# Two-layer hybrid block: neighborhood attention, grouped-query attention and a bidirectional scan

A Trainium2 kernel in Tile, and a series of changes to it. Each change is traced through the code, then its result is given.

Each of `L = 2` layers projects a normalised input, held as a high part `hh` and a low part `hl`, through TensorE matmuls into PSUM tags `S`, `PT` and `sm`. The results feed neighborhood attention `na()`, grouped-query attention `gqa()` and a scan `ssd()`; the attention queries and keys, the gate `z` and the residual input pass through DRAM tiles. `interleave` advances the generators in turn, so attention, scan and the modulation matmuls of `extra()` mix in one code order. Almost every tile comes from a tag with a fixed number of slots, for the tags in the lists `XT`, `HT` and `GT` counted in `BUFS`, and tags serve different purposes at different times. Tile draws all data dependencies between engines and DMA queues, and a tile waits for a slot until an earlier tile of its tag has had its last access.

## The inputs

The reference program's inputs, by name, type and shape:

~~~text
x: float32 [1, 512, 1024]
c: float32 [1, 1024]
ctx: float32 [1, 256, 1024]
c_ctx: float32 [1024]
mod_w: float32 [2, 1024, 6144]
mod_b: float32 [2, 6144]
norm_attn_w: float32 [2, 1024]
norm_ffn_w: float32 [2, 1024]
w_in: float32 [2, 1024, 2832]
na_rpb: float32 [2, 4, 15, 31]
ssd_conv_w: float32 [2, 5, 1024]
ssd_conv_b: float32 [2, 1024]
ssd_dt_bias: float32 [2, 2, 8]
ssd_a_log: float32 [2, 2, 8]
ssd_d: float32 [2, 8]
ssd_norm_w: float32 [2, 512]
q_norm_w: float32 [2, 64]
k_norm_w: float32 [2, 64]
w_out: float32 [2, 1024, 1024]
ffn_w_gate: float32 [2, 1024, 2816]
ffn_w_up: float32 [2, 1024, 2816]
ffn_w_down: float32 [2, 2816, 1024]
final_norm_w: float32 [1024]
~~~

## The kernel

This version passes the check below. Parts that the changes do not touch are left out, as marked.

~~~python
import math
from contextlib import ExitStack
import concourse.bass as bass
import concourse.tile as tile
from concourse import mybir
from concourse._compat import with_exitstack
F32 = mybir.dt.float32
F32R = mybir.dt.float32r
AF = mybir.ActivationFunctionType
ALU = mybir.AluOpType
AX = mybir.AxisListType
P = 128
D = 1024
KB = 8
NX = 512
NC = 256
NT = NX + NC
NHID = 22
EPS = 1e-6
L = 2
@with_exitstack
def hybrid_kernel(ctx: ExitStack, tc: tile.TileContext, a, out, dbg=None):
    nc = tc.nc
    dbg = dbg or {}
    cst = ctx.enter_context(tc.tile_pool(name="cst", bufs=1))
    sb = ctx.enter_context(tc.tile_pool(name="sb", bufs=1))
    ps = ctx.enter_context(tc.tile_pool(name="ps", bufs=1, space=bass.MemoryType.PSUM))
    dr = ctx.enter_context(tc.tile_pool(name="dr", bufs=1, space=bass.MemoryType.DRAM))
    uid = [0]
    def nm(s):
        uid[0] += 1
        return f"{s}_{uid[0]}"
    def T(pool, tag, bufs, shape, dt=F32):
        return pool.tile(shape, dt, tag=tag, bufs=bufs, name=nm(tag))
    XT = ["KA", "KA", "KB", "KB", "QN", "QN", "QN", "QN"]
    HT = ["HY"] * 4 + ["HS"] * 4 + ["HZ"] * 4 + ["PHA"] * 2 + ["PHB"] * 2
    GT = ["GV"] * 2 + ["GX"] * 4 + ["GB"] * 2 + ["GT"] * 2 + ["GC"] * 2 + ["GK", "GR", "GR", "GR"]
    BUFS = {t: (XT + HT + GT).count(t) for t in XT + HT + GT}
    BUFS.update(XFB=2, YO=1, HD=1)
    def slot(tag, dt=F32, shape=(P, NT)):
        return T(sb, tag, BUFS[tag], list(shape), dt)
    def ma(shape=(P, 776), dt=F32):
        return T(sb, "MA", 2, list(shape), dt)
    def mb(shape=(P, 776), dt=F32):
        return T(sb, "MB", 2, list(shape), dt)
    def mc(shape, dt=F32):
        return T(sb, "MC", 1, list(shape), dt)
    def sa(shape=(P, 256), dt=F32):
        return T(sb, "SA", 2, list(shape), dt)
    def sb_(shape=(P, 256), dt=F32):
        return T(sb, "SB", 2, list(shape), dt)
    def tiny(n):
        if n <= 16:
            return T(sb, "tiny", 14, [P, n])
        return T(sb, "tiny36", 5, [P, n]) if n <= 36 else T(sb, "tiny96", 4, [P, n])
    def ps_s():
        return T(ps, "S", 2, [P, 1024])
    def ps_t():
        return T(ps, "PT", 2, [P, 512])
    def ps_sm():
        return T(ps, "sm", 2, [P, 512])
    class Split:
        def __init__(self):
            self.t = [ps_t(), None]
        def __getitem__(self, idx):
            c0, c1 = idx[1].start, idx[1].stop
            if c0 < 512:
                return self.t[0][:, c0:c1]
            if self.t[1] is None:
                self.t[1] = ps_sm()
            return self.t[1][:, c0 - 512 : c1 - 512]
    WB = {"wr": 2, "wh": 3, "wl": 3}
    V = nc.vector
    S = nc.scalar
    G = nc.gpsimd
    PE = nc.tensor
    POW = G
    c0 = cst.tile([P, 146], F32, name="c0", tag="c0")
    nc.sync.dma_start(c0, a["cpk0"])
    ident = c0[:, 0:P]
    cv = c0[:, P : P + 16]
    sel = c0[:, P + 16 : P + 18]
    ones = cst.tile([P, P], F32, name="ones", tag="ones")
    V.memset(ones, 1.0)
    mhalf = cst.tile([P, 64], F32, name="mhalf", tag="mhalf")
    V.memset(mhalf, -0.5)
    def load_consts():
        ncol = a["cpk1"].shape[1]
        c1 = cst.tile([P, ncol], F32, name="c1", tag="c1")
        nc.scalar.dma_start(c1, a["cpk1"])
        nrow = a["crow"].shape[1]
        c2 = cst.tile([P, nrow], F32, name="c2", tag="c2")
        nc.scalar.dma_start(c2, a["crow"].to_broadcast([P, nrow]))
        pos = [0, 0]
        def take(i, n):
            t = (c1, c2)[i][:, pos[i] : pos[i] + n]
            pos[i] += n
            return t
        r = {}
        for k in ("mod_b", "naw", "nfw", "convw", "convb", "ssdnw"):
            n = {"mod_b": 48, "naw": 8, "nfw": 8, "convw": 40, "convb": 8, "ssdnw": 4}[k]
            r[k] = [take(0, n) for _ in range(L)]
        r["masks"] = take(0, 4 * P)
        r["nam"] = take(0, 144)
        r["cosT"] = take(0, 256)
        r["sinT"] = take(0, 256)
        for k, n in (("dtb", 16), ("alog", 16), ("dsk", 8), ("qnw", 64), ("knw", 64)):
            r[k] = [take(1, n) for _ in range(L)]
        for l in range(L):
            V.tensor_scalar_mul(r["convw"][l], r["convw"][l], 0.5)
            V.tensor_scalar_mul(r["convb"][l], r["convb"][l], 0.5)
            V.tensor_scalar_mul(r["qnw"][l], r["qnw"][l], 0.125)
            S.activation(r["alog"][l], r["alog"][l], AF.Exp)
            V.tensor_scalar_mul(r["alog"][l], r["alog"][l], -1.0)
        return r
    cs = cst.tile([P, KB, 32], F32, name="cs", tag="cs")
    V.memset(cs, 0.0)
    sg0 = tiny(16)
    S.activation(sg0, cv, AF.Silu)
    V.tensor_copy(cs[:, :, 0:2], sg0.rearrange("p (k v) -> p k v", v=2))
    modT = [[None] * 12 for _ in range(L)]
    wtag = [0]
    def mod_loads(l, c, tags):
        w, k = [], 0
        for tag in tags:
            if tag in WB:
                wt, n = T(sb, tag, WB[tag], [P, 2, 512]), 2
            else:
                wt, n = T(sb, tag, BUFS[tag], [P, 1, 512]), 1
            src = a["mod_w"][l, k * P : (k + n) * P, c * 512 : (c + 1) * 512]
            nc.sync.dma_start(wt, src.rearrange("(k p) n -> p k n", p=P))
            w += [wt[:, i, :] for i in range(n)]
            k += n
        return w
    def mod_chunk(l, c, w=None):
        pm = ps_s()
        cc = T(sb, "cc", 1, [P, KB, 32])
        G.tensor_copy(out=cc, in_=cs)
        if w is None:
            w = mod_loads(l, c, [("wr", "wh", "wl")[(wtag[0] + i) % 3] for i in range(4)])
            wtag[0] += 4
        for k in range(KB):
            j = k % 4
            PE.matmul(
                pm[32 * j : 32 * j + 32, 0:512], lhsT=cc[:, k, :], rhs=w[k],
                start=(k < 4), stop=(k >= 4), tile_position=(0, 32 * j),
            )
        pt = pm[:, 512:520]
        for hf in range(2):
            ms = T(sb, "QF", 2, [P, 256])
            V.tensor_copy(ms, pm[:, hf * 256 : hf * 256 + 256])
            for s in range(2):
                o = 4 * hf + 2 * s
                PE.matmul(pt[:, o : o + 2], lhsT=ms[:, s * P : (s + 1) * P], rhs=sel, start=True, stop=True)
        m = cst.tile([P, 4, 2], F32, name=f"mod{l}_{c}", tag=f"mod{l}_{c}")
        V.tensor_tensor(
            m, pt.rearrange("p (s v) -> p s v", v=2),
            mod_b[l][:, 4 * c : 4 * c + 4].unsqueeze(2).to_broadcast([P, 4, 2]), ALU.add,
        )
        modT[l][c] = m
    def mod_ap(l, which, d, v):
        return modT[l][which * 2 + d // 4][:, d % 4, v : v + 1]
    def scale_tiles(l, which, nw):
        res = []
        for i in range(2):
            c = which * 2 + i
            t = cst.tile([P, 4, 2], F32, name=f"sc{l}_{c}", tag=f"sc{l}_{c}")
            V.scalar_tensor_tensor(
                t, modT[l][c], 1.0, nw[:, 4 * i : 4 * i + 4].unsqueeze(2).to_broadcast([P, 4, 2]),
                ALU.add, ALU.mult,
            )
            res.append(t)
        return res
    def rsqrt_small(ssq, n, inv):
        v = tiny(n)
        V.tensor_scalar(out=v, in0=ssq, scalar1=inv, scalar2=EPS, op0=ALU.mult, op1=ALU.add)
        return rsqrt(v, n)
    def rsqrt(v, n):
        y = tiny(n)
        POW.tensor_tensor(out=y, in0=v, in1=mhalf[:, 0:n], op=ALU.pow)
        t = tiny(n)
        V.scalar_tensor_tensor(t, y, -0.5, y, ALU.mult, ALU.mult)
        V.tensor_tensor(t, t, v, ALU.mult)
        r = tiny(n)
        V.scalar_tensor_tensor(r, t, 1.5, y, ALU.add, ALU.mult)
        return r
    def parts(ntok):
        return [(0, 0, NX)] + ([(1, NX, NT)] if ntok > NX else [])
    def split(hi, lo, src, scale=None):
        if scale is None:
            S.activation(hi, src, AF.Copy)
            V.tensor_tensor(lo, src, hi.bitcast(F32), ALU.subtract)
        else:
            S.activation(hi, src, AF.Copy, scale=scale)
            V.scalar_tensor_tensor(lo, src, scale, hi.bitcast(F32), ALU.mult, ALU.subtract)
    def h_tiles():
        return [slot(HT[d], F32R) for d in range(KB)], [slot(HT[8 + d], F32R) for d in range(KB)]
    def spread(rstd, n):
        pb = ps_sm()
        for tb in range(n // P):
            PE.matmul(
                pb[:, tb * P : (tb + 1) * P], lhsT=rstd[:, tb : tb + 1].to_broadcast([P, P]),
                rhs=ident, start=True, stop=True,
            )
        pbs = T(sb, "pr", 3, [P, NX])[:, 0:n]
        S.activation(pbs, pb[:, 0:n], AF.Copy)
        return pbs
# ... lines 208 to 223 left out
    def load_w(src, n):
        raw = T(sb, "wr", 2, [P, n])
        nc.sync.dma_start(raw, src)
        hi = T(sb, "wh", 3, [P, n], F32R)
        lo = T(sb, "wl", 3, [P, n], F32R)
        S.activation(hi, raw, AF.Copy)
        V.tensor_tensor(lo, raw, hi.bitcast(F32), ALU.subtract)
        return hi, lo
    def proj_ws(pt, wh, wl, xh, xl, nk, segs, ks=None):
        order = ks or list(range(nk))
        for k in order:
            w0 = wh[:, k * P : (k + 1) * P]
            w1 = wl[:, k * P : (k + 1) * P]
            for i, (w, xx) in enumerate(((w0, xh[k]), (w0, xl[k]), (w1, xh[k]))):
                for c0, c1 in segs:
                    PE.matmul(
                        pt[:, c0:c1], lhsT=w, rhs=xx[:, c0:c1],
                        start=(k == (0 if len(order) == 1 else order[0]) and i == 0),
                        stop=(k == (nk - 1 if len(order) == 1 else order[-1]) and i == 2),
                    )
    def proj_as(pt, ws, n, kper, xh, xl, t):
        for k in range(KB):
            wh, wl = ws[k // kper]
            o = (k % kper) * n
            h0, l0 = (z[k][:, t * P : (t + 1) * P] for z in (xh, xl))
            for i, (s, w) in enumerate(((h0, wh), (h0, wl), (l0, wh))):
                PE.matmul(
                    pt[:, 0:n], lhsT=s, rhs=w[:, o : o + n],
                    start=(k == 0 and i == 0), stop=(k == KB - 1 and i == 2),
                )
    def load_half(dst, src, r0, half, n):
        nc.sync.dma_start(dst[64 * half : 64 * half + 64, 0:n].bitcast(F32), src[r0 : r0 + 64, 0:n])
    def prep_q(src, r0, n):
        Q = slot("QN", F32R)
        for i in range(2):
            load_half(Q, src[i], r0, i, n)
        return Q
    def prep_k(src, r0):
        r = []
        for i in range(2):
            K = slot("KA" if i == 0 else "KB", F32R)
            for hf in range(2):
                load_half(K, src[i], r0, hf, NT)
            r.append(K)
        return r
    def attn(qk, V2, xk, kts, qcols, t2s, ydst):
        nkt = len(kts)
        nk = nkt * P
        nq = len(qcols) * P
        ng = (nkt + 2) // 3
        yt = sb_()
        for qi, q0 in enumerate(qcols):
            ph = [slot("PH" + "AB"[j], F32, (P, 6, P)) for j in range(2)]
            for j in range(2):
                Q, K1, K2 = qk[j]
                st = ps_s()
                o0 = 512 - (xk[1] - xk[0]) if xk else 512
                for i, K in enumerate((K1, K2)):
                    if xk:
                        PE.matmul(
                            st[:, o0:512], lhsT=Q[:, q0 : q0 + P], rhs=K[:, xk[0] : xk[1]],
                            start=(i == 0), stop=(i == 1),
                        )
                    PE.matmul(st[:, 512:768], lhsT=Q[:, q0 : q0 + P], rhs=K[:, 512:768], start=(i == 0), stop=(i == 1))
                m = tiny(8)
                if t2s is not None:
                    V.tensor_tensor_reduce(
                        out=st[:, o0:512], in0=st[:, o0:512], in1=t2s[j][qi], scale=1.0, scalar=-3.0e38,
                        op0=ALU.add, op1=ALU.max, accum_out=m[:, 0:1],
                    )
                    V.tensor_reduce(out=m[:, 1:2], in_=st[:, 512:768], op=ALU.max, axis=AX.X)
                    V.tensor_scalar(
                        out=m[:, 2:3], in0=m[:, 0:1], scalar1=m[:, 1:2], scalar2=-1.0, op0=ALU.max, op1=ALU.mult
                    )
                else:
                    V.tensor_reduce(out=m[:, 0:1], in_=st[:, o0:768], op=ALU.max, axis=AX.X)
                    V.tensor_scalar_mul(m[:, 2:3], m[:, 0:1], -1.0)
                pr = T(sb, "pr", 3, [P, nk])
                S.activation(pr, st[:, o0:768], AF.Exp, bias=m[:, 2:3], accum_out=m[:, 3:4])
                V.reciprocal(m[:, 4:5], m[:, 3:4])
                G.tensor_scalar(out=pr, in0=pr, scalar1=m[:, 4:5], scalar2=1.0, op0=ALU.mult, op1=ALU.mult)
                for i in range(ng):
                    n = min(3, nkt - 3 * i)
                    pt = ps_t()
                    for k in range(n):
                        kk = 3 * i + k
                        PE.transpose(pt[:, k * P : (k + 1) * P], pr[:, kk * P : (kk + 1) * P], ident)
                    ptv = pt[:, 0 : n * P].rearrange("p (k q) -> p k q", q=P)
                    dst = ph[j][:, 3 * i : 3 * i + n, :]
                    if i % 2 == 0:
                        S.activation(dst, ptv, AF.Copy)
                    else:
                        V.tensor_copy(dst, ptv)
            pv = ps_sm()
            for k in range(nkt):
                for j in range(2):
                    PE.matmul(
                        pv[64 * j : 64 * j + 64, 0:P], lhsT=V2(kts[k], j), rhs=ph[j][:, k, :],
                        start=(k == 0), stop=(k == nkt - 1), tile_position=(0, 64 * j),
                    )
            qs = slice(qi * P, (qi + 1) * P)
            if len(ydst.shape) == 3:
                yv = yt[:, 0:nq].rearrange("p (r c) -> p c r", r=8)[:, 16 * qi : 16 * qi + 16, :]
                S.activation(yv, pv[:, 0:P].rearrange("p (c r) -> p c r", r=8), AF.Copy)
            else:
                S.activation(yt[:, qs], pv[:, 0:P], AF.Copy)
        yv = yt[:, 0:nq]
        if len(ydst.shape) == 3:
            yv = yv.rearrange("p (r c) -> p r c", r=8)
        nc.scalar.dma_start(ydst, yv)
    xT = [slot(t) for t in XT]
    ssq0 = tiny(12)
    def load_tok(tb):
        src = a["x"][tb * P : (tb + 1) * P, :] if tb < 4 else a["ctx"][(tb - 4) * P : (tb - 3) * P, :]
        for hf in range(2):
            pt = (ps_t if hf == 0 else ps_sm)()
            xin = (ma if hf == 0 else mb)([P, 512])
            nc.sync.dma_start(xin, src[:, hf * 512 : hf * 512 + 512])
            for i in range(4):
                PE.transpose(pt[:, i * P : (i + 1) * P], xin[:, i * P : (i + 1) * P], ident)
            S.activation(xin, xin, AF.Square, accum_out=ssq0[:, 6 * hf + tb : 6 * hf + tb + 1])
            for i in range(4):
                d = 4 * hf + i
                if d % 2 == 0:
                    S.activation(xT[d][:, tb * P : (tb + 1) * P], pt[:, i * P : (i + 1) * P], AF.Copy)
                else:
                    V.tensor_copy(xT[d][:, tb * P : (tb + 1) * P], pt[:, i * P : (i + 1) * P])
    for tb in range(4):
        load_tok(tb)
    mw = [mod_loads(0, 0, GT[0:8]), mod_loads(0, 2, GT[8:16])]
    C = load_consts()
    mod_b, naw, nfw = C["mod_b"], C["naw"], C["nfw"]
    convb, ssdnw = C["convb"], C["ssdnw"]
    convw = [t.rearrange("p (b j) -> p b j", j=5) for t in C["convw"]]
    dtb, alog, dsk, qnw, knw = (C[k] for k in ("dtb", "alog", "dsk", "qnw", "knw"))
    mU, mL, mSL, mSU = (C["masks"][:, i * P : (i + 1) * P] for i in range(4))
# ... lines 360 to 373 left out
    mod_chunk(0, 3, mw[1])
    def interleave(*gens):
        total = max(n for n, _ in gens)
        pos = [0] * len(gens)
        for i in range(total):
            for k, (n, g_) in enumerate(gens):
                while pos[k] < n and pos[k] * total <= i * n:
                    next(g_, None)
                    pos[k] += 1
        for n, g_ in gens:
            for _ in g_:
                pass
    for l in range(L):
# ... lines 387 to 399 left out
        def wblk(i):
            return load_w(a["w_blk"][l, i].rearrange("p k c -> p (k c)"), 1024)
        def spill(pt, n, name, scale, perm):
            if perm:
                hi, lo = ma([P, NT], F32R), mb([P, NT], F32R)
            else:
                hi, lo = (T(sb, "pr", 3, [P, NT], F32R) for _ in range(2))
            if perm:
                pr_ = [(0, 512)] + ([(512, n)] if n > 512 else [])
            else:
                pr_ = [(0, n)]
            for c0, c1 in pr_:
                sv, hv, lv = pt[:, c0:c1], hi[:, c0:c1], lo[:, c0:c1]
                if perm and c0 == 0:
                    sv = sv.rearrange("p (r c) -> p c r", c=64)
                    hv, lv = (z.rearrange("p (c r) -> p c r", r=8) for z in (hv, lv))
                if scale == 1.0:
                    split(hv, lv, sv)
                else:
                    split(hv, lv, sv, scale)
            r = []
            for t in (hi, lo):
                d = dr.tile([P, NT], F32, name=nm(name), tag=nm(name))
                nc.scalar.dma_start(d[:, 0:n], t[:, 0:n].bitcast(F32))
                r.append(d)
            return r
        ws = [wblk(i) for i in range(2)]
        pts = [ps_s(), Split()]
        for seg in osegs:
            for k in range(KB):
                for w, pt in zip(ws, pts):
                    proj_ws(pt, w[0], w[1], hh, hl, KB, [seg], [k])
        for d in range(KB):
            t = dr.tile([P, NT], F32, name=nm("xsp"), tag=f"xsp{l}_{d}")
            nc.sync.dma_start(t[:, 0:ntok], xT[d][:, 0:ntok])
            xsp.append(t)
        nqk = [spill(pts[i], ntok, "nq", 0.125, True) for i in range(2)]
        for i in range(2, 4):
            w = wblk(i)
            pt = ps_s()
            proj_ws(pt, w[0], w[1], hh, hl, KB, asegs)
            nqk.append(spill(pt, NT, "nk", 1.0, True))
        Vn = []
        for b in range(2):
            w = wblk(4 + b)
            pt = ps_s()
            proj_ws(pt, w[0], w[1], hh, hl, KB, asegs)
            t = mb([P, NT])
            S.activation(
                t[:, 0:512].rearrange("p (c r) -> p c r", r=8), pt[:, 0:512].rearrange("p (r c) -> p c r", c=64),
# ... lines 450 to 459 left out
        ydr = [dr.tile([P, NT], F32, name=nm("ydr"), tag=nm("ydr")) for _ in range(4)]
        nhalf = 2 if last else 3
        def na_bias(h, half):
            t2 = slot("GR", F32, (P, 2, 48, 8))
            rp = a["rpb"][l, h]
            for i in range(2):
                r0 = 32 - 16 * (half + i)
                nc.sync.dma_start(t2[:, i], rp[:, r0 : r0 + 48, :])
            G.tensor_tensor(
                out=t2, in0=t2, in1=nam[:, half : half + 2].unsqueeze(3).to_broadcast([P, 2, 48, 8]), op=ALU.add
            )
            return [t2[:, i].rearrange("p c r -> p (c r)") for i in range(2)]
        def na():
            for b in range(2):
                qk = []
                for j in range(2):
                    Q = prep_q(nqk[b], 64 * j, ntok)
                    qk.append((Q, *prep_k(nqk[2 + b], 64 * j)))
                def vsel(kt, j):
                    return Vn[b][:, kt, 64 * j : 64 * j + 64]
                for half in range(nhalf):
                    if half < 2:
                        yv = ydr[b][:, 0:512].rearrange("p (r c) -> p r c", c=64)
                        attn(
                            qk, vsel, (128 * half, 128 * half + 384), [half, half + 1, half + 2, 4, 5],
                            [256 * half, 256 * half + 128], [na_bias(2 * b + j, half) for j in range(2)],
                            yv[:, :, 32 * half : 32 * half + 32],
                        )
                    else:
                        attn(qk, vsel, None, [4, 5], [512, 640], None, ydr[b][:, 512:768])
                    yield
        Vg = slot("GK", F32, (P, 6, P))
        dtr = T(sb, "dtr", 1, [P, 6, 16])
        raws = [slot("GR", F32, (P, 6, P)) for _ in range(3)]
        ssr = tiny(36)
        if last:
            V.memset(ssr, 1.0)
        gqk = [None] * 3
        def head_in(pt, i, t):
            S.activation(raws[i][:, t, :], pt, AF.Copy)
            sq = sa([P, P])
            S.activation(sq, pt, AF.Square)
            o = 12 * i + 2 * t
            V.tensor_reduce(
                out=ssr[:, o : o + 2], in_=sq.rearrange("p (h c) -> p h c", c=64), op=ALU.add, axis=AX.X
            )
        def head_out(i, wvec, r, n):
            raw = raws[i]
            v4 = lambda ap: ap.rearrange("p t (h c) -> p t h c", c=64)
            v7 = lambda ap: ap.rearrange("p t (h f s c) -> p t h f s c", f=2, s=2, c=16)
            nt = n // P
            for t in range(nt):
                w3 = wvec.unsqueeze(1).to_broadcast([P, 2, 64])
                rv = raw[:, t, :].rearrange("p (h c) -> p h c", c=64)
                G.tensor_tensor(out=rv, in0=rv, in1=w3, op=ALU.mult)
            c = T(sb, "pr", 3, [P, 4, P])
            s = T(sb, "pr", 3, [P, 4, P])
            for t in range(4):
                rv = raw[:, t, :]
                cb = cosT[:, t, :].unsqueeze(1).to_broadcast([P, 2, 64])
                G.tensor_tensor(
                    out=c[:, t, :].rearrange("p (h c) -> p h c", c=64), in0=rv.rearrange("p (h c) -> p h c", c=64),
                    in1=cb, op=ALU.mult,
                )
            sv = sinT.rearrange("p t (f s c) -> p t f s c", f=2, s=2)
            for h in range(2):
                x5 = raw[:, 0:4, 64 * h : 64 * h + 64].rearrange("p t (f s c) -> p t f s c", f=2, s=2)
                o5 = s[:, :, 64 * h : 64 * h + 64].rearrange("p t (f s c) -> p t f s c", f=2, s=2)
                for f in range(2):
                    for k in range(2):
                        V.tensor_tensor(o5[:, :, f, k, :], x5[:, :, f, 1 - k, :], sv[:, :, f, k, :], ALU.mult)
            V.tensor_tensor(c, c, s, ALU.add)
            rb = r[:, 12 * i : 12 * i + 12].rearrange("p (t h) -> p t h", h=2).unsqueeze(3)
            V.tensor_tensor(v4(raw[:, 0:4, :]), v4(c), rb[:, 0:4].to_broadcast([P, 4, 2, 64]), ALU.mult)
            if nt > 4:
                V.tensor_tensor(
                    v4(raw[:, 4:nt, :]), v4(raw[:, 4:nt, :]), rb[:, 4:nt].to_broadcast([P, nt - 4, 2, 64]), ALU.mult
                )
            pt = ps_s()
            for t in range(nt):
                PE.transpose(pt[:, t * P : (t + 1) * P], raw[:, t, :], ident)
            gqk[i] = spill(pt, n, "gq", 1.0, False)
        def p_kv():
            wkv = []
            for i in range(3):
                k0, k1 = 3 * i, min(3 * i + 3, 8)
                wkv.append(load_w(a["w_kvdt"][l, :, k0:k1, :].rearrange("p k c -> p (k c)"), (k1 - k0) * 272))
            for t in range(6):
                pt = ps_sm() if t % 2 else ps_t()
                proj_as(pt, wkv, 272, 3, hh, hl, t)
                V.tensor_copy(Vg[:, t, :], pt[:, 128:256])
                V.tensor_tensor(dtr[:, t, :], pt[:, 256:272], dtb[l], ALU.add)
                head_in(pt[:, 0:P], 0, t)
        def p_q():
            wq = [load_w(a["w_q"][l, i].rearrange("p k c -> p (k c)"), 1024) for i in range(2)]
            for t in range(ntt):
                pt = ps_sm() if t % 2 else ps_t()
                proj_as(pt, wq, 256, 4, hh, hl, t)
                for i in range(2):
                    head_in(pt[:, i * P : (i + 1) * P], 1 + i, t)
        def gqa():
            for g in range(2):
                kk = prep_k(gqk[0], 64 * g)
                qk = [(prep_q(gqk[1 + g], 64 * j, ntok), *kk) for j in range(2)]
                def vsel(kt, j):
                    return Vg[:, kt, 64 * g : 64 * g + 64]
                for half in range(nhalf):
                    if half < 2:
                        attn(
                            qk, vsel, (0, 512), list(range(6)), [256 * half, 256 * half + 128], None,
                            ydr[2 + g][:, 256 * half : 256 * half + 256],
                        )
                    else:
                        attn(qk, vsel, None, [4, 5], [512, 640], None, ydr[2 + g][:, 512:768])
                    yield
        xs = [[slot("GX", F32, (P, 3, 256)) for _ in range(2)] for _ in range(2)]
        Bs, BT, CT = [None] * 2, [None] * 2, [None] * 2
        def p_xbc(b):
            conly = last and b >= 6
            w = wblk(6 + b)
            pt = ps_s()
            proj_ws(pt, w[0], w[1], hh, hl, KB, xsegs if conly else asegs)
            cp = ma()
            wid = 512 if conly else 770
            G.memset(cp[:, 0:2], 0.0)
            G.memset(cp[:, 514:516], 0.0)
            S.activation(cp[:, 2:514], pt[:, 0:512], AF.Copy)
            if not conly:
                G.memset(cp[:, 772:774], 0.0)
                S.activation(cp[:, 516:772], pt[:, 512:768], AF.Copy)
            ac = mb()
            V.tensor_scalar(
                out=ac[:, 0:wid], in0=cp[:, 0:wid], scalar1=convw[l][:, b, 0:1], scalar2=convb[l][:, b : b + 1],
                op0=ALU.mult, op1=ALU.add,
            )
            for j in range(1, 5):
                V.scalar_tensor_tensor(
                    ac[:, 0:wid], cp[:, j : j + wid], convw[l][:, b, j : j + 1], ac[:, 0:wid], ALU.mult, ALU.add
                )
            th = cp
            S.activation(th[:, 0:wid], ac[:, 0:wid], AF.Tanh)
            o = ac if b < 4 else slot("GT" if b < 6 else "GC")
            V.scalar_tensor_tensor(o[:, 0:512], th[:, 0:512], 1.0, ac[:, 0:512], ALU.add, ALU.mult)
            if not conly:
                V.scalar_tensor_tensor(o[:, 512:768], th[:, 514:770], 1.0, ac[:, 514:770], ALU.add, ALU.mult)
            if b < 6:
                if b >= 4:
                    Bs[b - 4] = slot("GB", F32, (P, 6, P))
                    BT[b - 4] = o
                for i in range(2):
                    pt = ps_t()
                    for k in range(3):
                        t = 3 * i + k
                        PE.transpose(pt[:, k * P : (k + 1) * P], o[:, t * P : (t + 1) * P], ident)
                    src = pt[:, 0:384].rearrange("p (t c) -> p t c", c=P)
                    if b < 4:
                        dst = xs[b // 2][i][:, :, (b % 2) * P : (b % 2) * P + P]
                    else:
                        dst = Bs[b - 4][:, 3 * i : 3 * i + 3, :]
                    S.activation(dst, src, AF.Copy)
            else:
                CT[b - 6] = o
        zsp = [dr.tile([P, 6, 256], F32, name=nm("zsp"), tag=nm("zsp")) for _ in range(2)]
        def p_z(g):
            wz = [load_w(a["w_z"][l, g, i].rearrange("p k c -> p (k c)"), 1024) for i in range(2)]
            for t in range(ntt):
                pt = ps_sm() if t % 2 else ps_t()
                proj_as(pt, wz, 256, 4, hh, hl, t)
                th = sa()
                S.activation(th, pt[:, 0:256], AF.Tanh, scale=0.5)
                V.scalar_tensor_tensor(th, th, 1.0, pt[:, 0:256], ALU.add, ALU.mult)
                nc.scalar.dma_start(zsp[g][:, t, :], th)
        p_kv()
        p_q()
        r = rsqrt_small(ssr, 36, 1.0 / 64)
        for b in range(8):
            p_xbc(b)
            if b < 3:
                head_out(b, qnw[l] if b else knw[l], r, ntok if b else NT)
        p_z(0)
        p_z(1)
        dtv = T(sb, "dtv", 1, [P, 6, 16])
        dA = T(sb, "dA", 1, [P, 6, 16])
        fl = lambda t: t.rearrange("p c h -> p (c h)")
        tmp = tiny(96)
        e1 = tiny(96)
        s1 = tiny(96)
        s2 = tiny(96)
        V.tensor_scalar_mul(tmp, fl(dtr), -1.0)
        V.tensor_tensor(tmp, fl(dtr), tmp, ALU.min)
        S.activation(e1, tmp, AF.Exp)
        V.tensor_scalar_add(tmp, e1, 2.0)
        V.reciprocal(s1, tmp)
        V.tensor_tensor(s1, s1, e1, ALU.mult)
        V.tensor_tensor(s2, s1, s1, ALU.mult)
        V.tensor_scalar(out=tmp, in0=s2, scalar1=2.0 / 17, scalar2=2.0 / 15, op0=ALU.mult, op1=ALU.add)
        for kk in (13, 11, 9, 7, 5, 3, 1):
            V.tensor_tensor(tmp, tmp, s2, ALU.mult)
            V.tensor_scalar_add(tmp, tmp, 2.0 / kk)
        V.tensor_tensor(tmp, tmp, s1, ALU.mult)
        V.scalar_tensor_tensor(fl(dtv), fl(dtr), 0.0, tmp, ALU.max, ALU.add)
        V.tensor_tensor(dA, dtv, alog[l].unsqueeze(1).to_broadcast([P, 6, 16]), ALU.mult)
        pd = ps_sm()
        for i, m in enumerate((mU, mL, mSL, mSU, ones)):
            PE.matmul(pd[:, i * 96 : (i + 1) * 96], lhsT=m, rhs=fl(dA), start=True, stop=True)
        EX = T(sb, "EX", 1, [P, 5, 6, 16])
        S.activation(EX.rearrange("p a c h -> p (a c h)"), pd[:, 0:480], AF.Exp)
        tdt = T(sb, "tdt", 1, [P, 6, 16])
        V.tensor_tensor(tdt[:, :, 0:8], dtv[:, :, 0:8], EX[:, 2, :, 0:8], ALU.mult)
        V.tensor_tensor(tdt[:, :, 8:16], dtv[:, :, 8:16], EX[:, 3, :, 8:16], ALU.mult)
        def hb(ap, w):
            return ap.unsqueeze(2).to_broadcast([P, ap.shape[1], w])
        ych = list(range(ntt))
        y = [[slot(t).rearrange("p (t c) -> p t c", c=256) for t in tt] for tt in (("HY", "HY"), ("HY", "HY"))]
        def ysl(g, c):
            return y[g][c // 3][:, c % 3, :]
        def xsl(g, c):
            return xs[g][c // 3][:, c % 3, :].rearrange("p (h q) -> p h q", q=64)
        def diag(c, g):
            h0 = 4 * g
            ua = ma([P, 4, P])
            la = mb([P, 4, P])
            G.tensor_tensor(
                out=ua, in0=mU.unsqueeze(1).to_broadcast([P, 4, P]), in1=hb(dA[:, c, h0 : h0 + 4], P), op=ALU.mult
            )
            V.tensor_tensor(la, mL.unsqueeze(1).to_broadcast([P, 4, P]), hb(dA[:, c, 8 + h0 : 12 + h0], P), ALU.mult)
            pd = ps_sm()
            PE.matmul(pd, lhsT=mSL, rhs=ua, start=True, stop=False)
            PE.matmul(pd, lhsT=mSU, rhs=la, start=False, stop=True)
            pg = pd[:, 0:P]
            cs_ = slice(c * P, (c + 1) * P)
            E = ua
            S.activation(E.rearrange("p h t -> p (h t)"), pd, AF.Exp)
            PE.matmul(pg, lhsT=BT[g][:, cs_], rhs=CT[g][:, cs_], start=True, stop=True)
            gu = sa([P, P])
            gl = sb_([P, P])
            V.tensor_tensor(gu, pg, mU, ALU.mult)
            V.tensor_tensor(gl, pg, mL, ALU.mult)
            Wb = la
            V.tensor_tensor(Wb, E, gl.unsqueeze(1).to_broadcast([P, 4, P]), ALU.mult)
            V.tensor_tensor(E, E, gu.unsqueeze(1).to_broadcast([P, 4, P]), ALU.mult)
            xfb = T(sb, "XFB", 2, [P, 2, 4, 64])
            G.tensor_tensor(out=xfb[:, 0], in0=xsl(g, c), in1=hb(dtv[:, c, h0 : h0 + 4], 64), op=ALU.mult)
            V.tensor_tensor(xfb[:, 1], xsl(g, c), hb(dtv[:, c, 8 + h0 : 12 + h0], 64), ALU.mult)
            py = pd[:, 256:512]
            for h in range(4):
                o = py[:, h * 64 : h * 64 + 64]
                PE.matmul(o, lhsT=E[:, h, :], rhs=xfb[:, 0, h, :], start=True, stop=False)
                PE.matmul(o, lhsT=Wb[:, h, :], rhs=xfb[:, 1, h, :], start=False, stop=True)
            ydst = ysl(g, c)
            G.tensor_tensor(
                out=ydst.rearrange("p (h q) -> p h q", q=64), in0=xsl(g, c), in1=hb(dsk[l][:, h0 : h0 + 4], 64), op=ALU.mult
            )
            V.tensor_tensor(ydst, py, ydst, ALU.add)
        fo = [4, 5, 0, 1, 2, 3]
        bo = [5, 4, 3, 2, 1, 0]
        hst = [None]
        def step(i):
            hs = hst[0]
            nhs = [slot("HS")[:, 0:512] for _ in range(2)] if i < 5 else None
            for dd, order in enumerate((fo, bo)):
                c = order[i]
                if i > 0 and c in ych:
                    py = ps_t()
                    for g in range(2):
                        PE.matmul(
# ... lines 726 to 760 left out
        def load_z():
            for g in range(2):
                for i in range((ntt + 2) // 3):
                    n = min(3, ntt - 3 * i)
                    t = slot("HZ").rearrange("p (t c) -> p t c", c=256)
                    nc.sync.dma_start(t[:, 0:n, :], zsp[g][:, 3 * i : 3 * i + n, :])
                    zt.append(t)
        YT = ["GX"] * 4 + ["GB"] * 2 + ["GT"] * 2 + ["GV"] * 2 + ["GC"] * 2 + ["GK", "GR", "GR", "GR"]
# ... lines 769 to 783 left out
        def y_out(b):
            pt = ps_s()
            for t in range(ntt):
                PE.transpose(pt[:, t * P : (t + 1) * P], ysl(b // 2, t)[:, (b % 2) * P : (b % 2) * P + P], ident)
            k = 2 + b
            yh[k], yl[k] = (slot(t, F32R) for t in YT[2 * b : 2 * b + 2])
            split(yh[k][:, 0:ntok], yl[k][:, 0:ntok], pt[:, 0:ntok], ssdnw[l][:, b : b + 1])
        def y_in(b):
            src = ma([P, NT]) if b % 2 else mb([P, NT])
            nc.sync.dma_start(src[:, 0:ntok], ydr[b][:, 0:ntok])
            k = b if b < 2 else b + 4
            yh[k], yl[k] = (slot(t, F32R) for t in YT[8 + 2 * b : 10 + 2 * b])
            split(yh[k][:, 0:ntok], yl[k][:, 0:ntok], src[:, 0:ntok])
        def ssd():
            load_z()
            if not last:
                for c in (4, 5):
                    for g in range(2):
                        diag(c, g)
                        yield
            for i in range(6):
                step(i)
                yield
                if i == 1 and not last:
                    gate(4, 5)
                    yield
                for c in {0: (0, 3), 2: (1, 2)}.get(i, ()):
                    for g in range(2):
                        diag(c, g)
                        yield
                if i == 4:
                    gate(1, 2)
                    yield
            gate(0, 3)
            yield
        def extra():
            todo = [(1, c) for c in range(4, 12)] if last else [(0, c) for c in range(4, 12)] + [(1, c) for c in range(4)]
            for z in todo:
                mod_chunk(*z)
                yield
        def att():
            for _ in na():
                yield
            for _ in gqa():
                yield
        interleave((4 * nhalf, att()), (17 if last else 22, ssd()), (8 if last else 12, extra()))
        for b in range(4):
            y_out(b)
        for b in range(4):
            y_in(b)
        xT = [slot(t) for t in XT]
        for d in range(KB):
            nc.sync.dma_start(xT[d][:, 0:ntok], xsp[d][:, 0:ntok])
        acc = None
        korder = [2, 3, 4, 5, 0, 1, 6, 7]
        def residual(d, pt, which, prts, sqacc):
            nonlocal acc
            for v, c0, c1 in prts:
                V.scalar_tensor_tensor(
                    xT[d][:, c0:c1], pt[:, c0:c1], mod_ap(l, which, d, v), xT[d][:, c0:c1], ALU.mult, ALU.add
                )
            if not sqacc:
                return None
            c0, c1 = prts[0][1], prts[-1][2]
            if d == 0:
                acc = mc([P, NT])
                sq = acc[:, c0:c1]
            else:
                sq = mb([P, NT])[:, c0:c1]
            S.activation(sq, xT[d][:, c0:c1], AF.Square)
            if 0 < d < KB - 1:
                V.tensor_tensor(acc[:, c0:c1], acc[:, c0:c1], sq, ALU.add)
            return sq
        def token_sums(src, n):
            pq = ps_sm()
            for tb in range(n):
                PE.matmul(
                    pq[:, tb : tb + 1], lhsT=src[:, tb * P : (tb + 1) * P], rhs=ones[:, 0:1], start=True, stop=True
                )
            return pq[:, 0:n]
# ... lines 864 to 886 left out
        def load_wo(d):
            return load_w(a["w_out"][l, d].rearrange("p k c -> p (k c)"), 1024)
# ... lines 889 to 895 left out
        def norm2(part, r_):
            if not hs2:
                hs2.extend(h_tiles())
            make_h(l, xT, hs2, r_, part, 3, sc2)
        tail_blocks(load_wo, KB, yh, yl, 2, korder, norm2)
        hh, hl = hs2
        def load_gu(name, j):
            return load_w(a[name][l, j].rearrange("p k c -> p (k c)"), 1024)
# ... lines 904 to 949 left out
            def load_dn(d):
                return load_w(a["w_down"][l, d, :, j0 : j0 + ng, :].rearrange("p k c -> p (k c)"), ng * P)
# ... lines 952 to 974 left out
    def act(w):
        n = w.shape[-1]
        return w.reshape(2, 2, 4, 128, n).transpose(0, 1, 3, 2, 4)
# ... lines 978 to 1022 left out
def kernel(**inputs):
# ... lines 1024 to 1028 left out
    for k, v in arrs.items():
        arrays[f"in_{k}_dram"] = v
        aps[k] = nc.dram_tensor(f"in_{k}_dram", v.shape, mybir.dt.from_np(v.dtype), kind="ExternalInput").ap()
    o = nc.dram_tensor("out_0_dram", (512, 1024), F32, kind="ExternalOutput").ap()
# ... lines 1033 to 1037 left out
~~~

## The check

Each version is built for the chip and then run in the instruction-level simulator with its race detector on. The run must end, and the outputs must be finite and agree with the reference within bounds. A version can fail by a data race (a PSUM bank conflict among them), a semaphore race, a deadlock, NaN or inf, wrong values, a read of memory that it has not written, or a refusal by the build. The simulator fills memory that was never written with NaN and refuses most reads of bytes that still belong to an earlier tile. Tile gives a tile its slot at its first write; tiles of one tag take their slots in the order in which the code first writes them, while other ready work may be reordered; a deadlock over slots is found when the kernel is built.

## Change 1, to the kernel above

~~~diff
--- before.py
+++ after.py
@@ -32,7 +32,7 @@
         return f"{s}_{uid[0]}"
     def T(pool, tag, bufs, shape, dt=F32):
         return pool.tile(shape, dt, tag=tag, bufs=bufs, name=nm(tag))
-    XT = ["KA", "KA", "KB", "KB", "QN", "QN", "QN", "QN"]
+    XT = ["KA", "KA", "KB", "KB", "QN", "QN", "PHA", "PHB"]
     HT = ["HY"] * 4 + ["HS"] * 4 + ["HZ"] * 4 + ["PHA"] * 2 + ["PHB"] * 2
     GT = ["GV"] * 2 + ["GX"] * 4 + ["GB"] * 2 + ["GT"] * 2 + ["GC"] * 2 + ["GK", "GR", "GR", "GR"]
     BUFS = {t: (XT + HT + GT).count(t) for t in XT + HT + GT}
@@ -53,8 +53,11 @@
         if n <= 16:
             return T(sb, "tiny", 14, [P, n])
         return T(sb, "tiny36", 5, [P, n]) if n <= 36 else T(sb, "tiny96", 4, [P, n])
-    def ps_s():
-        return T(ps, "S", 2, [P, 1024])
+    turn = [0]
+    def ps_s(i=None):
+        if i is None:
+            i = turn[0] = 1 - turn[0]
+        return T(ps, f"S{i}", 1, [P, 1024])
     def ps_t():
         return T(ps, "PT", 2, [P, 512])
     def ps_sm():
@@ -266,7 +269,7 @@
                 load_half(K, src[i], r0, hf, NT)
             r.append(K)
         return r
-    def attn(qk, V2, xk, kts, qcols, t2s, ydst):
+    def attn(qk, V2, xk, kts, qcols, t2s, ydst, side=False):
         nkt = len(kts)
         nk = nkt * P
         nq = len(qcols) * P
@@ -276,7 +279,7 @@
             ph = [slot("PH" + "AB"[j], F32, (P, 6, P)) for j in range(2)]
             for j in range(2):
                 Q, K1, K2 = qk[j]
-                st = ps_s()
+                st = ps_s(1 if t2s is not None or side else j)
                 o0 = 512 - (xk[1] - xk[0]) if xk else 512
                 for i, K in enumerate((K1, K2)):
                     if xk:
@@ -330,7 +333,7 @@
         yv = yt[:, 0:nq]
         if len(ydst.shape) == 3:
             yv = yv.rearrange("p (r c) -> p r c", r=8)
-        nc.scalar.dma_start(ydst, yv)
+        nc.sync.dma_start(ydst, yv)
     xT = [slot(t) for t in XT]
     ssq0 = tiny(12)
     def load_tok(tb):
@@ -420,7 +423,7 @@
             r = []
             for t in (hi, lo):
                 d = dr.tile([P, NT], F32, name=nm(name), tag=nm(name))
-                nc.scalar.dma_start(d[:, 0:n], t[:, 0:n].bitcast(F32))
+                nc.sync.dma_start(d[:, 0:n], t[:, 0:n].bitcast(F32))
                 r.append(d)
             return r
         ws = [wblk(i) for i in range(2)]
@@ -486,7 +489,7 @@
                             yv[:, :, 32 * half : 32 * half + 32],
                         )
                     else:
-                        attn(qk, vsel, None, [4, 5], [512, 640], None, ydr[b][:, 512:768])
+                        attn(qk, vsel, None, [4, 5], [512, 640], None, ydr[b][:, 512:768], True)
                     yield
         Vg = slot("GK", F32, (P, 6, P))
         dtr = T(sb, "dtr", 1, [P, 6, 16])
@@ -577,7 +580,7 @@
         def p_xbc(b):
             conly = last and b >= 6
             w = wblk(6 + b)
-            pt = ps_s()
+            pt = ps_s(0 if b >= 3 else None)
             proj_ws(pt, w[0], w[1], hh, hl, KB, xsegs if conly else asegs)
             cp = ma()
             wid = 512 if conly else 770
@@ -588,9 +591,8 @@
                 G.memset(cp[:, 772:774], 0.0)
                 S.activation(cp[:, 516:772], pt[:, 512:768], AF.Copy)
             ac = mb()
-            V.tensor_scalar(
-                out=ac[:, 0:wid], in0=cp[:, 0:wid], scalar1=convw[l][:, b, 0:1], scalar2=convb[l][:, b : b + 1],
-                op0=ALU.mult, op1=ALU.add,
+            S.activation(
+                ac[:, 0:wid], cp[:, 0:wid], AF.Identity, scale=convw[l][:, b, 0:1], bias=convb[l][:, b : b + 1]
             )
             for j in range(1, 5):
                 V.scalar_tensor_tensor(
@@ -628,16 +630,21 @@
                 th = sa()
                 S.activation(th, pt[:, 0:256], AF.Tanh, scale=0.5)
                 V.scalar_tensor_tensor(th, th, 1.0, pt[:, 0:256], ALU.add, ALU.mult)
-                nc.scalar.dma_start(zsp[g][:, t, :], th)
+                nc.sync.dma_start(zsp[g][:, t, :], th)
         p_kv()
         p_q()
         r = rsqrt_small(ssr, 36, 1.0 / 64)
-        for b in range(8):
+        for b in range(3):
             p_xbc(b)
-            if b < 3:
-                head_out(b, qnw[l] if b else knw[l], r, ntok if b else NT)
-        p_z(0)
-        p_z(1)
+            head_out(b, qnw[l] if b else knw[l], r, ntok if b else NT)
+        def rest():
+            for b in range(3, 8):
+                p_xbc(b)
+                yield
+            for g in range(2):
+                p_z(g)
+                yield
+        interleave((2 * nhalf, na()), (7, rest()))
         dtv = T(sb, "dtv", 1, [P, 6, 16])
         dA = T(sb, "dA", 1, [P, 6, 16])
         fl = lambda t: t.rearrange("p c h -> p (c h)")
@@ -821,12 +828,7 @@
             for z in todo:
                 mod_chunk(*z)
                 yield
-        def att():
-            for _ in na():
-                yield
-            for _ in gqa():
-                yield
-        interleave((4 * nhalf, att()), (17 if last else 22, ssd()), (8 if last else 12, extra()))
+        interleave((2 * nhalf, gqa()), (17 if last else 22, ssd()), (8 if last else 12, extra()))
         for b in range(4):
             y_out(b)
         for b in range(4):
~~~

The change runs `na()` alongside the remaining `p_xbc` and `p_z` work, splits PSUM tag `S` into `S0` and `S1`, moves two `xT` tiles to `PHA`/`PHB`, and shifts some stores and the first convolution tap to other engines. Two things are to be checked: whether `attn` can get `PHA` and `PHB` slots while `rest()` still reads `hl`, and whether single-slot `S0` and `S1` are always released without a circular wait.

`XT` now ends in `"PHA", "PHB"`, so `BUFS` counts three slots for each tag. Two of each hold `hl`, which `proj_as` reads until `p_z(1)` ends. The third held `xT[6]` or `xT[7]`; both are stored to `xsp` before `nqk` is formed, and `residual` works on tiles reloaded from there. So `ph[0]` and `ph[1]` have one slot each without `rest()`. Their last read, `rhs=ph[j][:, k, :]`, precedes the next `qi`, and every copy into `ph` empties a `PT` tile.

Each `attn` call of `na()` takes `S1`, through `t2s` or `side`; `p_xbc(3)` to `p_xbc(7)` take `S0`. The last reader of `st` is the `AF.Exp`, and the `AF.Copy` lines into `cp` end an `S0` tile, both ahead of the next tile of that tag. In the later `interleave`, `gqa()` and `mod_chunk` share both tags, but each finishes with its tile before its generator yields.

`QN` falls to two slots, one `prep_q` pair, whose score matmuls precede the loads of the next pair. In code order these first writes find their slot free, so no circle forms. `AF.Identity` with `scale` and `bias` computes the same tap.

Verdict: it passes the check.

Result: the version passed the check.

## Change 2, on top of change 1

~~~diff
--- before.py
+++ after.py
@@ -32,7 +32,7 @@
         return f"{s}_{uid[0]}"
     def T(pool, tag, bufs, shape, dt=F32):
         return pool.tile(shape, dt, tag=tag, bufs=bufs, name=nm(tag))
-    XT = ["KA", "KA", "KB", "KB", "QN", "QN", "PHA", "PHB"]
+    XT = ["KA", "KA", "KB", "KB", "QN", "QN", "QN", "QN"]
     HT = ["HY"] * 4 + ["HS"] * 4 + ["HZ"] * 4 + ["PHA"] * 2 + ["PHB"] * 2
     GT = ["GV"] * 2 + ["GX"] * 4 + ["GB"] * 2 + ["GT"] * 2 + ["GC"] * 2 + ["GK", "GR", "GR", "GR"]
     BUFS = {t: (XT + HT + GT).count(t) for t in XT + HT + GT}
~~~

The change returns the last two `xT` tiles from tags `PHA` and `PHB` to `QN`, which also changes the slot counts in `BUFS`. Two things are to be checked: whether the four `QN` slots serve both `xT` and the tiles of `prep_q`, and whether `PHA` and `PHB` still have a slot for the `ph` tiles of `attn` while `rest()` has yet to read `hl`.

`XT.count("QN")` is 4, and `HT` and `GT` add none. The `xT` tiles there are stored to `xsp` before `na()` starts. `prep_q` takes one slot per `j`, so `b = 0` and `b = 1` fill the four, and later pairs follow the last score matmul of earlier ones. `QN` suffices.

`PHA` and `PHB` fall from three slots to two. `HT` puts `hl[4]` and `hl[5]` in `PHA`, `hl[6]` and `hl[7]` in `PHB`, and `proj_as` reads all eight until `p_z(1)` ends. `interleave` begins with both positions at 0 and calls `na()` first. There `nkt` is 5 and `ng` is 2, so the transposes for `j = 0` fill both `PT` slots. Each is freed only by its copy into `ph[0]`, which waits for `PHA`.

`PHA` waits for `p_z(1)`. `p_z` takes `ps_t()` at even `t`, and those tiles come after the `j = 1` tiles of `attn`, which find no `PT` slot. `PHA` waits for `p_z`, `p_z` for `PT`, and `PT` for `PHA`. Separate `S0` and `S1` leave this circle closed.

Verdict: it deadlocks.

Result: the version deadlocked.

~~~text
DeadlockException: Deadlock detected!
Tile cc_640_3467 (needed by I-3468, InstTensorCopy from kernel.py::141) is waiting for a slot of tag 'cc' of pool 'sb' (bufs=1); all of that tag's slots are held by cc_620_3382.
Tile KA_436_2381 (needed by I-2382, InstDMACopy from kernel.py::258) is waiting for a slot of tag 'KA' of pool 'sb' (bufs=2); all of that tag's slots are held by KA_314_1722, KA_317_1731.
Tile KB_437_2384 (needed by I-2385, InstDMACopy from kernel.py::258) is waiting for a slot of tag 'KB' of pool 'sb' (bufs=2); all of that tag's slots are held by KB_315_1725, KB_318_1734.
Tile QN_580_3217 (needed by I-3218, InstDMACopy from kernel.py::258) is waiting for a slot of tag 'QN' of pool 'sb' (bufs=4); all of that tag's slots are held by QN_313_1719, QN_316_1728, QN_435_2378, QN_438_2387.
[cut]
~~~

## Change 3, to the kernel above

~~~diff
--- before.py
+++ after.py
@@ -632,12 +632,17 @@
         p_kv()
         p_q()
         r = rsqrt_small(ssr, 36, 1.0 / 64)
-        for b in range(8):
+        for b in range(3):
             p_xbc(b)
-            if b < 3:
-                head_out(b, qnw[l] if b else knw[l], r, ntok if b else NT)
-        p_z(0)
-        p_z(1)
+            head_out(b, qnw[l] if b else knw[l], r, ntok if b else NT)
+        def rest():
+            for b in range(3, 8):
+                p_xbc(b)
+                yield
+            for g in range(2):
+                p_z(g)
+                yield
+        interleave((2 * nhalf, na()), (7, rest()))
         dtv = T(sb, "dtv", 1, [P, 6, 16])
         dA = T(sb, "dA", 1, [P, 6, 16])
         fl = lambda t: t.rearrange("p c h -> p (c h)")
@@ -821,12 +826,7 @@
             for z in todo:
                 mod_chunk(*z)
                 yield
-        def att():
-            for _ in na():
-                yield
-            for _ in gqa():
-                yield
-        interleave((4 * nhalf, att()), (17 if last else 22, ssd()), (8 if last else 12, extra()))
+        interleave((2 * nhalf, gqa()), (17 if last else 22, ssd()), (8 if last else 12, extra()))
         for b in range(4):
             y_out(b)
         for b in range(4):
~~~

The change interleaves `na()` with the last five `p_xbc` calls and both `p_z` calls, leaving `gqa()` to run beside `ssd()` and `extra()`. Two things are to be checked: whether the `ph` tiles of `attn` can get `PHA` and `PHB` slots before `rest()` has finished reading `hl`, and whether the `S` and `PT` tiles shared by `attn` and `p_xbc` are released without waiting on later tiles.

`BUFS["PHA"]` and `BUFS["PHB"]` are 2, and `h_tiles` fills them with `hl[4]` to `hl[7]`. Every `proj_ws` in `p_xbc` and every `proj_as` in `p_z` reads all eight `hl` tiles, the last at the end of `p_z(1)`. `interleave` starts with both positions at 0, so the first `attn` call stands before `p_xbc(3)`. Its first copy into `ph[0]` must therefore wait for reads that come later in the code.

`st` leaves `S` through `AF.Exp` into `pr`, so the first `S` tiles pass on to `p_xbc(3)`. `PT` does not pass on. With `nkt = 5`, `ng` is 2: the `j = 0` transposes occupy both slots, and only `S.activation(dst, ptv, AF.Copy)` and `V.tensor_copy(dst, ptv)` into `ph[0]` release them.

Tiles of one tag are first written in code order. The next `PT` tile is that of `j = 1`; the transposes of `p_xbc(3)` and the even `t` of `p_z` queue behind it. So the copies wait for `PHA`, `PHA` for `p_z(1)`, `p_z(1)` for `PT`, and `PT` for the copies. The circle is closed with two slots in each tag.

Verdict: it deadlocks.

Result: the version deadlocked.

~~~text
DeadlockException: Deadlock detected!
Tile cc_640_3467 (needed by I-3468, InstTensorCopy from kernel.py::138) is waiting for a slot of tag 'cc' of pool 'sb' (bufs=1); all of that tag's slots are held by cc_620_3382.
Tile KA_436_2381 (needed by I-2382, InstDMACopy from kernel.py::255) is waiting for a slot of tag 'KA' of pool 'sb' (bufs=2); all of that tag's slots are held by KA_314_1722, KA_317_1731.
Tile KB_437_2384 (needed by I-2385, InstDMACopy from kernel.py::255) is waiting for a slot of tag 'KB' of pool 'sb' (bufs=2); all of that tag's slots are held by KB_315_1725, KB_318_1734.
Tile QN_580_3217 (needed by I-3218, InstDMACopy from kernel.py::255) is waiting for a slot of tag 'QN' of pool 'sb' (bufs=4); all of that tag's slots are held by QN_313_1719, QN_316_1728, QN_435_2378, QN_438_2387.
[cut]
~~~

## Change 4, on top of change 1

~~~diff
--- before.py
+++ after.py
@@ -32,7 +32,7 @@
         return f"{s}_{uid[0]}"
     def T(pool, tag, bufs, shape, dt=F32):
         return pool.tile(shape, dt, tag=tag, bufs=bufs, name=nm(tag))
-    XT = ["KA", "KA", "KB", "KB", "QN", "QN", "PHA", "PHB"]
+    XT = ["KA", "KA", "KB", "KB", "QN", "QN", "QN", "QN"]
     HT = ["HY"] * 4 + ["HS"] * 4 + ["HZ"] * 4 + ["PHA"] * 2 + ["PHB"] * 2
     GT = ["GV"] * 2 + ["GX"] * 4 + ["GB"] * 2 + ["GT"] * 2 + ["GC"] * 2 + ["GK", "GR", "GR", "GR"]
     BUFS = {t: (XT + HT + GT).count(t) for t in XT + HT + GT}
@@ -123,13 +123,15 @@
     V.tensor_copy(cs[:, :, 0:2], sg0.rearrange("p (k v) -> p k v", v=2))
     modT = [[None] * 12 for _ in range(L)]
     wtag = [0]
-    def mod_loads(l, c, tags):
+    def mod_loads(l, c, tags, after=None):
         w, k = [], 0
         for tag in tags:
             if tag in WB:
                 wt, n = T(sb, tag, WB[tag], [P, 2, 512]), 2
             else:
                 wt, n = T(sb, tag, BUFS[tag], [P, 1, 512]), 1
+            if after is not None:
+                G.tensor_copy(out=wt[:, :, 0:1], in_=after[:, 0:n, 0:1])
             src = a["mod_w"][l, k * P : (k + n) * P, c * 512 : (c + 1) * 512]
             nc.sync.dma_start(wt, src.rearrange("(k p) n -> p k n", p=P))
             w += [wt[:, i, :] for i in range(n)]
@@ -137,10 +139,10 @@
         return w
     def mod_chunk(l, c, w=None):
         pm = ps_s()
-        cc = T(sb, "cc", 1, [P, KB, 32])
+        cc = T(sb, "HC" if w is None else "MC", 1, [P, KB, 32])
         G.tensor_copy(out=cc, in_=cs)
         if w is None:
-            w = mod_loads(l, c, [("wr", "wh", "wl")[(wtag[0] + i) % 3] for i in range(4)])
+            w = mod_loads(l, c, [("wr", "wh", "wl")[(wtag[0] + i) % 3] for i in range(4)], cc)
             wtag[0] += 4
         for k in range(KB):
             j = k % 4
@@ -333,7 +335,7 @@
         yv = yt[:, 0:nq]
         if len(ydst.shape) == 3:
             yv = yv.rearrange("p (r c) -> p r c", r=8)
-        nc.sync.dma_start(ydst, yv)
+        nc.scalar.dma_start(ydst, yv)
     xT = [slot(t) for t in XT]
     ssq0 = tiny(12)
     def load_tok(tb):
@@ -423,7 +425,7 @@
             r = []
             for t in (hi, lo):
                 d = dr.tile([P, NT], F32, name=nm(name), tag=nm(name))
-                nc.sync.dma_start(d[:, 0:n], t[:, 0:n].bitcast(F32))
+                nc.scalar.dma_start(d[:, 0:n], t[:, 0:n].bitcast(F32))
                 r.append(d)
             return r
         ws = [wblk(i) for i in range(2)]
@@ -630,7 +632,7 @@
                 th = sa()
                 S.activation(th, pt[:, 0:256], AF.Tanh, scale=0.5)
                 V.scalar_tensor_tensor(th, th, 1.0, pt[:, 0:256], ALU.add, ALU.mult)
-                nc.sync.dma_start(zsp[g][:, t, :], th)
+                nc.scalar.dma_start(zsp[g][:, t, :], th)
         p_kv()
         p_q()
         r = rsqrt_small(ssr, 36, 1.0 / 64)
~~~

The change returns two `xT` tiles to `QN`, puts `cc` under `HC` or `MC`, makes later weight loads follow a small copy from `cc`, and issues three stores from the scalar queue. Two things are to be checked: whether `cc` and `acc` can share the one `MC` slot, and whether `PHA` and `PHB` have a slot for `ph` in `na()` while `rest()` still needs `hl`.

`mod_chunk(0, 3, mw[1])` passes `w`, so its `cc` takes the one `MC` slot. Its last readers are the eight matmuls with `lhsT=cc[:, k, :]`, ahead of the layer loop. `acc = mc([P, NT])` is taken in `residual`, inside that loop, so the two follow one another. Calls from `extra()` pass no `w` and use `HC`.

Returning two `xT` tiles to `QN` lowers `PHA` and `PHB` to the two entries each that `HT` lists. These are `hl[4]` to `hl[7]`, read by `proj_as` until `p_z(1)` ends. `interleave` calls `na()` before the first step of `rest()`. In that `attn`, `nkt = 5` gives `ng = 2`, and the `j = 0` transposes take both `PT` slots. They are released by the copies into `ph[0]`, whose first write needs `PHA`.

`p_z` needs `ps_t()` at `t = 0`, and this tile is ordered behind the `j = 1` transposes of `attn`, for which no `PT` slot is left. The `PHA` slot waits for `p_z(1)`, that for `PT`, and `PT` for a `PHA` slot. The new order of weight loads touches none of these waits.

Verdict: it deadlocks.

Result: the version deadlocked.

~~~text
DeadlockException: Deadlock detected!
Tile HC_640_3471 (needed by I-3472, InstTensorCopy from kernel.py::143) is waiting for a slot of tag 'HC' of pool 'sb' (bufs=1); all of that tag's slots are held by HC_620_3382.
Tile KA_436_2381 (needed by I-2382, InstDMACopy from kernel.py::260) is waiting for a slot of tag 'KA' of pool 'sb' (bufs=2); all of that tag's slots are held by KA_314_1722, KA_317_1731.
Tile KB_437_2384 (needed by I-2385, InstDMACopy from kernel.py::260) is waiting for a slot of tag 'KB' of pool 'sb' (bufs=2); all of that tag's slots are held by KB_315_1725, KB_318_1734.
Tile QN_580_3217 (needed by I-3218, InstDMACopy from kernel.py::260) is waiting for a slot of tag 'QN' of pool 'sb' (bufs=4); all of that tag's slots are held by QN_313_1719, QN_316_1728, QN_435_2378, QN_438_2387.
[cut]
~~~

## Change 5, to the kernel above

~~~diff
--- before.py
+++ after.py
@@ -664,6 +664,21 @@
             PE.matmul(pd[:, i * 96 : (i + 1) * 96], lhsT=m, rhs=fl(dA), start=True, stop=True)
         EX = T(sb, "EX", 1, [P, 5, 6, 16])
         S.activation(EX.rearrange("p a c h -> p (a c h)"), pd[:, 0:480], AF.Exp)
+        ncum = T(sb, "dtr", 1, [P, 6, 16])
+        crow = []
+        pc = ps_t()
+        for i, m in enumerate((mU, mL)):
+            PE.matmul(pc[0:96, i * P : (i + 1) * P], lhsT=fl(dA), rhs=m, start=True, stop=True)
+        cT = sa()
+        S.activation(cT[0:96, :], pc[0:96, 0:256], AF.Copy)
+        for i in range(2):
+            o = slice(8 * i, 8 * i + 8)
+            V.tensor_scalar_mul(
+                ncum[:, :, o], pd[:, 96 * i : 96 * i + 96].rearrange("p (c h) -> p c h", h=16)[:, :, o], -1.0
+            )
+            t = dr.tile([1, 96 * P], F32, name=nm("crow"), tag=nm("crow"))
+            nc.sync.dma_start(t.rearrange("o (r t) -> (o r) t", t=P), cT[0:96, i * P : (i + 1) * P])
+            crow.append(t)
         tdt = T(sb, "tdt", 1, [P, 6, 16])
         V.tensor_tensor(tdt[:, :, 0:8], dtv[:, :, 0:8], EX[:, 2, :, 0:8], ALU.mult)
         V.tensor_tensor(tdt[:, :, 8:16], dtv[:, :, 8:16], EX[:, 3, :, 8:16], ALU.mult)
@@ -677,27 +692,20 @@
             return xs[g][c // 3][:, c % 3, :].rearrange("p (h q) -> p h q", q=64)
         def diag(c, g):
             h0 = 4 * g
-            ua = ma([P, 4, P])
-            la = mb([P, 4, P])
-            G.tensor_tensor(
-                out=ua, in0=mU.unsqueeze(1).to_broadcast([P, 4, P]), in1=hb(dA[:, c, h0 : h0 + 4], P), op=ALU.mult
-            )
-            V.tensor_tensor(la, mL.unsqueeze(1).to_broadcast([P, 4, P]), hb(dA[:, c, 8 + h0 : 12 + h0], P), ALU.mult)
+            E, Wb = ma([P, 4, P]), mb([P, 4, P])
+            for i, t in enumerate((E, Wb)):
+                o = (16 * c + 8 * i + h0) * P
+                nc.sync.dma_start(t.rearrange("p h t -> p (h t)"), crow[i][:, o : o + 512].to_broadcast([P, 512]))
             pd = ps_sm()
-            PE.matmul(pd, lhsT=mSL, rhs=ua, start=True, stop=False)
-            PE.matmul(pd, lhsT=mSU, rhs=la, start=False, stop=True)
             pg = pd[:, 0:P]
             cs_ = slice(c * P, (c + 1) * P)
-            E = ua
-            S.activation(E.rearrange("p h t -> p (h t)"), pd, AF.Exp)
             PE.matmul(pg, lhsT=BT[g][:, cs_], rhs=CT[g][:, cs_], start=True, stop=True)
-            gu = sa([P, P])
-            gl = sb_([P, P])
-            V.tensor_tensor(gu, pg, mU, ALU.mult)
-            V.tensor_tensor(gl, pg, mL, ALU.mult)
-            Wb = la
-            V.tensor_tensor(Wb, E, gl.unsqueeze(1).to_broadcast([P, 4, P]), ALU.mult)
-            V.tensor_tensor(E, E, gu.unsqueeze(1).to_broadcast([P, 4, P]), ALU.mult)
+            for i, (t, m, pool) in enumerate(((E, mU, sa), (Wb, mL, sb_))):
+                for h in range(4):
+                    S.activation(t[:, h, :], t[:, h, :], AF.Exp, bias=ncum[:, c, 8 * i + h0 + h : 8 * i + h0 + h + 1])
+                gm = pool([P, P])
+                V.tensor_tensor(gm, pg, m, ALU.mult)
+                V.scalar_tensor_tensor(t, t, 1.0, gm.unsqueeze(1).to_broadcast([P, 4, P]), ALU.min, ALU.mult)
             xfb = T(sb, "XFB", 2, [P, 2, 4, 64])
             G.tensor_tensor(out=xfb[:, 0], in0=xsl(g, c), in1=hb(dtv[:, c, h0 : h0 + 4], 64), op=ALU.mult)
             V.tensor_tensor(xfb[:, 1], xsl(g, c), hb(dtv[:, c, 8 + h0 : 12 + h0], 64), ALU.mult)
~~~

The change builds the decay matrices in `diag` from cumulative sums, stored to DRAM as `crow` and broadcast back, with negated sums `ncum` as the `Exp` bias. Two things are to be checked: whether `ncum` takes the single `dtr` slot only after the last read of the earlier tile, and whether `E` and `Wb` equal the former decays on the kept triangle and stay finite off it.

`dtr` is last read in `V.scalar_tensor_tensor(fl(dtv), fl(dtr), 0.0, tmp, ALU.max, ALU.add)`. `ncum` is first written after `EX`, later in the code, and is read last in `diag`, before the next layer's `p_kv` writes a new `dtr`. The single slot passes cleanly.

`alog` becomes `-exp(alog)` and `dtv` is a softplus, so every `dA` is negative. `E` at row s, column t is `Exp` of the running sum at t minus that at s. For t ≥ s this equals the sum that `mSL` against `ua` gave. For t < s the former code had `mSU` against `la`, again negative sums. Now the exponent there is positive, up to 127 terms of |dA|.

fp32 overflows above 88.7, a mean of 0.70 per token; a softplus at zero with rate one already gives 0.693, and both factors can grow without limit. `ALU.min` stands after `AF.Exp`, so where the sum is larger `AF.Exp` writes inf into `E` first. Later `min` and the zeros of `gm` would remove it; the check fails the inf itself.

Verdict: it produces NaN or inf.

Result: the version produced NaN or inf.

~~~text
NonfiniteError: dt.float32@MA_450_2687_set+256:[[512, 128], [1, 128]]_acted has 1511 nonfinite elements, 9.222412109375%
~~~

## Change 6, on top of change 1

~~~diff
--- before.py
+++ after.py
@@ -33,7 +33,7 @@
     def T(pool, tag, bufs, shape, dt=F32):
         return pool.tile(shape, dt, tag=tag, bufs=bufs, name=nm(tag))
     XT = ["KA", "KA", "KB", "KB", "QN", "QN", "PHA", "PHB"]
-    HT = ["HY"] * 4 + ["HS"] * 4 + ["HZ"] * 4 + ["PHA"] * 2 + ["PHB"] * 2
+    HT = ["HY"] * 4 + ["HS"] * 4 + ["HZ"] * 4 + ["PHA", "PHB", "HC", "QN"]
     GT = ["GV"] * 2 + ["GX"] * 4 + ["GB"] * 2 + ["GT"] * 2 + ["GC"] * 2 + ["GK", "GR", "GR", "GR"]
     BUFS = {t: (XT + HT + GT).count(t) for t in XT + HT + GT}
     BUFS.update(XFB=2, YO=1, HD=1)
@@ -123,13 +123,15 @@
     V.tensor_copy(cs[:, :, 0:2], sg0.rearrange("p (k v) -> p k v", v=2))
     modT = [[None] * 12 for _ in range(L)]
     wtag = [0]
-    def mod_loads(l, c, tags):
+    def mod_loads(l, c, tags, after=None):
         w, k = [], 0
         for tag in tags:
             if tag in WB:
                 wt, n = T(sb, tag, WB[tag], [P, 2, 512]), 2
             else:
                 wt, n = T(sb, tag, BUFS[tag], [P, 1, 512]), 1
+            if after is not None:
+                G.tensor_copy(out=wt[:, :, 0:1], in_=after[:, 0:n, 0:1])
             src = a["mod_w"][l, k * P : (k + n) * P, c * 512 : (c + 1) * 512]
             nc.sync.dma_start(wt, src.rearrange("(k p) n -> p k n", p=P))
             w += [wt[:, i, :] for i in range(n)]
@@ -137,10 +139,10 @@
         return w
     def mod_chunk(l, c, w=None):
         pm = ps_s()
-        cc = T(sb, "cc", 1, [P, KB, 32])
+        cc = T(sb, "HC" if w is None else "MC", 1, [P, KB, 32])
         G.tensor_copy(out=cc, in_=cs)
         if w is None:
-            w = mod_loads(l, c, [("wr", "wh", "wl")[(wtag[0] + i) % 3] for i in range(4)])
+            w = mod_loads(l, c, [("wr", "wh", "wl")[(wtag[0] + i) % 3] for i in range(4)], cc)
             wtag[0] += 4
         for k in range(KB):
             j = k % 4
@@ -333,7 +335,7 @@
         yv = yt[:, 0:nq]
         if len(ydst.shape) == 3:
             yv = yv.rearrange("p (r c) -> p r c", r=8)
-        nc.sync.dma_start(ydst, yv)
+        nc.scalar.dma_start(ydst, yv)
     xT = [slot(t) for t in XT]
     ssq0 = tiny(12)
     def load_tok(tb):
@@ -423,7 +425,7 @@
             r = []
             for t in (hi, lo):
                 d = dr.tile([P, NT], F32, name=nm(name), tag=nm(name))
-                nc.sync.dma_start(d[:, 0:n], t[:, 0:n].bitcast(F32))
+                nc.scalar.dma_start(d[:, 0:n], t[:, 0:n].bitcast(F32))
                 r.append(d)
             return r
         ws = [wblk(i) for i in range(2)]
@@ -630,7 +632,7 @@
                 th = sa()
                 S.activation(th, pt[:, 0:256], AF.Tanh, scale=0.5)
                 V.scalar_tensor_tensor(th, th, 1.0, pt[:, 0:256], ALU.add, ALU.mult)
-                nc.sync.dma_start(zsp[g][:, t, :], th)
+                nc.scalar.dma_start(zsp[g][:, t, :], th)
         p_kv()
         p_q()
         r = rsqrt_small(ssr, 36, 1.0 / 64)
~~~

The change moves two `hl` tiles to tags `HC` and `QN`, puts `cc` under `HC` or `MC`, makes later weight loads follow a copy from `cc`, and returns three stores to the scalar queue. Two things are to be checked: whether `PHA`, `PHB` and `QN` leave enough slots for `attn` and `prep_q` while `hl` is live, and whether `HC` passes between `hl` and `cc` without a circular wait.

`HT` gives `hl[4]` to `PHA`, `hl[5]` to `PHB`, `hl[6]` to `HC` and `hl[7]` to `QN`. With `XT` the counts are `PHA` 2, `PHB` 2, `QN` 3 and `HC` 1. Once `xT` is stored to `xsp`, `hl` keeps one slot of each. One `PHA` and one `PHB` remain for `ph`, read last by the `pv` matmuls before the next `qi`, and two `QN` for the two `prep_q` tiles of a pair. Pair `b = 1` loads after the last score matmul of `b = 0`. So `attn` empties its `PT` tiles while `hl` is live.

`hl[6]` is read last in `p_z(1)`, inside the first `interleave`. `extra()` runs in the second: `cc` takes `HC`, feeds four copies in `mod_loads` and eight matmuls, and is finished before the next call. `norm2` takes `HC` again once that `interleave` has drained. Each holder's readers thus precede the next holder in code order. The call with `mw[1]` uses `MC`, which `acc` takes only in `residual`.

The load rewrites all of `wt`, including the copied column, so weights keep their values.

Verdict: it passes the check.

Result: the version passed the check.
